# Mean-square reduction of the attention output in mix_out: split-precision matmuls on borrowed stationary buffers

A Trainium2 kernel in raw Bass, reviewed for correctness before it was run.

## The reference

~~~python
import math
import jax, jax.numpy as jnp
from jax import lax
import numpy as np
D_MODEL = 1024
BATCH = 1
SEQ = 2048
DEPTH = 1
CHUNK = 64
N_META = 16
Q_BLOCK = 128
MIX_WIDTH = D_MODEL
EPS = 1e-6
NEG = -1e30
DA_HEADS = 4
DA_WIDTH = MIX_WIDTH // 2
DA_V_DIM = DA_WIDTH // DA_HEADS
DA_HEAD_DIM = DA_V_DIM // 2
DA_QK = DA_HEADS * 2 * DA_HEAD_DIM
MLA_HEADS = 4
MLA_WIDTH = MIX_WIDTH - DA_WIDTH
MLA_V = MLA_WIDTH // MLA_HEADS
MLA_NOPE = 128
MLA_ROPE = 64
MLA_Q_RANK = D_MODEL // 4
MLA_KV_RANK = D_MODEL // 8
ROPE_THETA = 10000.0
IN_SIZES = (DA_QK, DA_QK, DA_WIDTH, MLA_Q_RANK, MLA_KV_RANK, MLA_ROPE)
IN_WIDTH = sum(IN_SIZES)
IN_SPLITS = tuple(int(s) for s in np.cumsum(IN_SIZES)[:-1])
D_FF = 4 * D_MODEL
kernel_name = "hymba_diffattn_mla_sandwich_block"
def _rms(x, g):
    xf = x.astype(jnp.float32)
    y = xf * lax.rsqrt(jnp.mean(xf * xf, axis=-1, keepdims=True) + EPS)
    return (y * g.astype(jnp.float32)).astype(x.dtype)
def _chunk_ids(pos):
    return jnp.where(pos < N_META, 0, (pos - N_META) // CHUNK + 1)
def _chunk_mask(qpos, kpos):
    return _chunk_ids(kpos)[None, :] <= _chunk_ids(qpos)[:, None]
def _sweep_query_blocks(fn, qs, L):
    n_blk = -(-L // Q_BLOCK)
    Lp = n_blk * Q_BLOCK
    def prep(q):
        b, h, _, d = q.shape
        q = jnp.pad(q, ((0, 0), (0, 0), (0, Lp - L), (0, 0)))
        return jnp.moveaxis(q.reshape(b, h, n_blk, Q_BLOCK, d), 2, 0)
    qpos = jnp.arange(Lp, dtype=jnp.int32).reshape(n_blk, Q_BLOCK)
    out = lax.map(lambda a: fn(a[0], *a[1]), (qpos, tuple(prep(q) for q in qs)))
    nb, b, h, qb, dv = out.shape
    out = jnp.moveaxis(out, 0, 2).reshape(b, h, Lp, dv)
    return out[:, :, :L]
def _rope_tables(L):
    inv_freq = 1.0 / (ROPE_THETA ** (jnp.arange(0, MLA_ROPE, 2, dtype=jnp.float32) / MLA_ROPE))
    ang = jnp.arange(L, dtype=jnp.float32)[:, None] * inv_freq[None, :]
    return jnp.cos(ang), jnp.sin(ang)
def _rope(x, cos, sin):
    half = x.shape[-1] // 2
    x1, x2 = x[..., :half], x[..., half:]
    c = cos.astype(x.dtype)
    s = sin.astype(x.dtype)
    return jnp.concatenate([x1 * c - x2 * s, x2 * c + x1 * s], axis=-1)
def _diff_attention(q, k, v, lq1, lk1, lq2, lk2, g_sub, lambda_init):
    B, L, _ = q.shape
    q = q.reshape(B, L, DA_HEADS, 2, DA_HEAD_DIM).transpose(0, 2, 1, 3, 4)
    k = k.reshape(B, L, DA_HEADS, 2, DA_HEAD_DIM).transpose(0, 2, 1, 3, 4)
    q1, q2 = q[..., 0, :], q[..., 1, :]
    k1, k2 = k[..., 0, :], k[..., 1, :]
    v = v.reshape(B, L, DA_HEADS, DA_V_DIM).transpose(0, 2, 1, 3)
    f32 = jnp.float32
    lam = (jnp.exp(jnp.sum(lq1.astype(f32) * lk1.astype(f32)))
           - jnp.exp(jnp.sum(lq2.astype(f32) * lk2.astype(f32))) + lambda_init)
    slopes = 2.0 ** (-8.0 * jnp.arange(1, DA_HEADS + 1, dtype=f32) / DA_HEADS)
    scale = DA_HEAD_DIM ** -0.5
    kpos = jnp.arange(L, dtype=jnp.int32)
    def blk(qp, q1b, q2b):
        mask = _chunk_mask(qp, kpos)
        dist = jnp.abs(qp[:, None] - kpos[None, :]).astype(f32)
        bias = jnp.where(mask[None], -slopes[:, None, None] * dist[None], NEG)
        s1 = jnp.einsum('bhqd,bhkd->bhqk', q1b, k1).astype(f32) * scale + bias
        s2 = jnp.einsum('bhqd,bhkd->bhqk', q2b, k2).astype(f32) * scale + bias
        a = jax.nn.softmax(s1, axis=-1) - lam * jax.nn.softmax(s2, axis=-1)
        return jnp.einsum('bhqk,bhkv->bhqv', a.astype(v.dtype), v)
    o = _sweep_query_blocks(blk, (q1, q2), L)
    o = _rms(o, g_sub) * (1.0 - lambda_init)
    return o.transpose(0, 2, 1, 3).reshape(B, L, DA_WIDTH)
def _mla(cq, ckv, kr, g_q, w_q_up, g_kv, w_kv_up, cos, sin):
    B, L, _ = cq.shape
    q = (_rms(cq, g_q) @ w_q_up).reshape(B, L, MLA_HEADS, MLA_NOPE + MLA_ROPE)
    q_nope = q[..., :MLA_NOPE]
    q_rope = _rope(q[..., MLA_NOPE:], cos[:, None, :], sin[:, None, :])
    kv = (_rms(ckv, g_kv) @ w_kv_up).reshape(B, L, MLA_HEADS, MLA_NOPE + MLA_V)
    k_nope, v = kv[..., :MLA_NOPE], kv[..., MLA_NOPE:]
    k_rope = _rope(kr, cos, sin)
    q = jnp.concatenate([q_nope, q_rope], axis=-1).transpose(0, 2, 1, 3)
    k = jnp.concatenate(
        [k_nope, jnp.broadcast_to(k_rope[:, :, None, :], (B, L, MLA_HEADS, MLA_ROPE))],
        axis=-1).transpose(0, 2, 1, 3)
    v = v.transpose(0, 2, 1, 3)
    scale = (MLA_NOPE + MLA_ROPE) ** -0.5
    kpos = jnp.arange(L, dtype=jnp.int32)
    def blk(qp, qb):
        bias = jnp.where(_chunk_mask(qp, kpos), 0.0, NEG).astype(jnp.float32)
        s = jnp.einsum('bhqd,bhkd->bhqk', qb, k).astype(jnp.float32) * scale + bias
        p = jax.nn.softmax(s, axis=-1)
        return jnp.einsum('bhqk,bhkv->bhqv', p.astype(v.dtype), v)
    o = _sweep_query_blocks(blk, (q,), L)
    return o.transpose(0, 2, 1, 3).reshape(B, L, MLA_WIDTH)
def setup_inputs(seed: int = 0) -> dict:
    key = jax.random.key(seed)
    ks = jax.random.split(key, 24)
    f32 = jnp.float32
    def nrm(k, shape, scale):
        return jax.random.normal(k, shape, f32) * scale
    def gain(k, shape):
        return 1.0 + 0.02 * jax.random.normal(k, shape, f32)
    return {
        "x": nrm(ks[0], (BATCH, SEQ, D_MODEL), 1.0),
        "meta_tokens": nrm(ks[1], (N_META, D_MODEL), 1.0),
        "g_attn_pre": gain(ks[2], (DEPTH, D_MODEL)),
        "w_in": nrm(ks[3], (DEPTH, D_MODEL, IN_WIDTH), D_MODEL ** -0.5),
        "da_lambda_q1": nrm(ks[4], (DEPTH, DA_HEAD_DIM), 0.1),
        "da_lambda_k1": nrm(ks[5], (DEPTH, DA_HEAD_DIM), 0.1),
        "da_lambda_q2": nrm(ks[6], (DEPTH, DA_HEAD_DIM), 0.1),
        "da_lambda_k2": nrm(ks[7], (DEPTH, DA_HEAD_DIM), 0.1),
        "g_da_sub": gain(ks[8], (DEPTH, DA_V_DIM)),
        "g_mla_q": gain(ks[9], (DEPTH, MLA_Q_RANK)),
        "w_mla_q_up": nrm(ks[10], (DEPTH, MLA_Q_RANK, MLA_HEADS * (MLA_NOPE + MLA_ROPE)), MLA_Q_RANK ** -0.5),
        "g_mla_kv": gain(ks[11], (DEPTH, MLA_KV_RANK)),
        "w_mla_kv_up": nrm(ks[12], (DEPTH, MLA_KV_RANK, MLA_HEADS * (MLA_NOPE + MLA_V)), MLA_KV_RANK ** -0.5),
        "w_o": nrm(ks[13], (DEPTH, MIX_WIDTH, D_MODEL), MIX_WIDTH ** -0.5),
        "g_attn_post": gain(ks[14], (DEPTH, D_MODEL)),
        "g_mlp_pre": gain(ks[15], (DEPTH, D_MODEL)),
        "w_ff1": nrm(ks[16], (DEPTH, D_MODEL, D_FF), D_MODEL ** -0.5),
        "w_ff2": nrm(ks[17], (DEPTH, D_FF, D_MODEL), D_FF ** -0.5),
        "g_mlp_post": gain(ks[18], (DEPTH, D_MODEL)),
    }
def reference(x, meta_tokens, g_attn_pre, w_in, da_lambda_q1, da_lambda_k1, da_lambda_q2,
              da_lambda_k2, g_da_sub, g_mla_q, w_mla_q_up, g_mla_kv, w_mla_kv_up, w_o,
              g_attn_post, g_mlp_pre, w_ff1, w_ff2, g_mlp_post):
    B = x.shape[0]
    meta = jnp.broadcast_to(meta_tokens.astype(x.dtype)[None], (B, N_META, D_MODEL))
    h = jnp.concatenate([meta, x], axis=1)
    L = h.shape[1]
    cos, sin = _rope_tables(L)
    for l in range(DEPTH):
        lambda_init = 0.8 - 0.6 * math.exp(-0.3 * l)
        u = _rms(h, g_attn_pre[l])
        proj = u @ w_in[l]
        q_da, k_da, v_da, cq, ckv, kr = jnp.split(proj, IN_SPLITS, axis=-1)
        y_da = _diff_attention(q_da, k_da, v_da, da_lambda_q1[l], da_lambda_k1[l],
                               da_lambda_q2[l], da_lambda_k2[l], g_da_sub[l], lambda_init)
        y_mla = _mla(cq, ckv, kr, g_mla_q[l], w_mla_q_up[l], g_mla_kv[l], w_mla_kv_up[l], cos, sin)
        mix = jnp.concatenate([y_da, y_mla], axis=-1) @ w_o[l]
        h = h + _rms(mix, g_attn_post[l])
        u = _rms(h, g_mlp_pre[l])
        f = jnp.square(jax.nn.relu(u @ w_ff1[l])) @ w_ff2[l]
        h = h + _rms(f, g_mlp_post[l])
    return h[:, N_META:]
_drawn_inputs = setup_inputs
def setup_inputs(seed=0):
    import zlib
    import numpy as np
    out = dict(_drawn_inputs(seed))
    spreads = {}
    factors = {'g_da_sub': 26.389,
     'g_mla_q': 8.0,
     'g_mla_kv': 8.0,
     'g_attn_post': 10.396,
     'g_mlp_pre': 38.593,
     'g_mlp_post': 62.882,
     'da_lambda_k1': 4.626,
     'da_lambda_q2': 4.882}
    for name, (base, spread) in spreads.items():
        noise = np.random.default_rng([zlib.crc32(name.encode()), seed]).standard_normal(out[name].shape)
        drawn = base * np.exp(spread * noise) if base else spread * noise
        out[name] = __import__('jax').numpy.asarray(drawn.astype(out[name].dtype))
    for name, factor in factors.items():
        out[name] = (out[name] * factor).astype(out[name].dtype)
    return out
~~~

## The kernel before

This version passed the check below.

Parts that the change does not touch are left out, as marked.

~~~python
import math
from contextlib import ExitStack
import numpy as np
import concourse.bass as bass
from concourse import mybir
F32 = mybir.dt.float32
F32R = mybir.dt.float32r
ALU = mybir.AluOpType
ACT = mybir.ActivationFunctionType
AX = mybir.AxisListType
P = 128
D = 1024
SEQ = 2048
META = 16
L = SEQ + META
CHUNK = 64
NT = SEQ // P
KD = D // P
EPS = 1e-6
NEG = -1e30
LOWEST = -3.0e38
DA_H, DA_HD, DA_V = 4, 64, 128
MLA_H, NOPE, ROPE, MLA_V = 4, 128, 64, 128
QR, KVR = 256, 128
DFF = 4096
DA_W = DA_H * DA_V
C_Q, C_KV, C_R = 3 * DA_W, 3 * DA_W + QR, 3 * DA_W + QR + KVR
IN_W = C_R + ROPE
LAMBDA_INIT = 0.8 - 0.6 * math.exp(-0.0)
DA_SCALE = DA_HD ** -0.5
MLA_SCALE = (NOPE + ROPE) ** -0.5
TOK_CHUNKS = [(0, META)] + [(META + 512 * i, 512) for i in range(SEQ // 512)]
LP = 2176
U0 = LP - L
R0, RP = 16, 2080
EVEN_CHUNKS = [(0, META + 3 * P)] + [(META + P * t, P * n) for t, n in ((3, 4), (7, 3), (10, 3), (13, 3))]
TILES = [(0, META)] + [(META + P * i, P) for i in range(NT)]
# ... lines 38 to 45 left out
def aligned(nc, ctx, name, shape, dt=F32, side="left"):
    n = math.prod(shape[1:])
    tile = ctx.enter_context(nc.sbuf_tensor(name, [shape[0], n + -n % (P if n >= P else 32)], dt, side=side))[:, 0:n]
    names = ["a", "b", "c", "d"][:len(shape) - 1]
    return tile if len(names) == 1 else tile.rearrange(f"p ({' '.join(names)}) -> p {' '.join(names)}", **dict(zip(names, shape[1:])))
class Memory:
# ... lines 52 to 58 left out
    def ps(self, name, cols=512):
        return self.ctx.enter_context(self.nc.psum_tensor(name, [P, cols], F32))
    def sem(self, name):
        self.sems.append(self.nc.alloc_semaphore(name))
# ... lines 63 to 91 left out
def in_proj(nc, io, scr, u_hi, u_lo, ident, g_col, eps, cv_w, up, shared):
    NM, NQ, FIRST, STEP = 2 * DA_W // P, len(EVEN_CHUNKS), 2, 2
    EARLY = [(q, m) for q in range(NQ) for m in range(FIRST)]
    SLOT = [0, 0, 1, 1, 2, 3, 4, 2, 3, 4]
    AHEAD, SEEN = 6, [sum(c0 < e0 + n for c0, _ in TILES) for e0, n in EVEN_CHUNKS]
    w_hi, w_lo, o_hi, o_lo, stored = shared.w_hi, shared.w_lo, shared.o_hi, shared.o_lo, shared.stored
    with ExitStack() as ctx:
        mem = Memory(nc, ctx, io.used)
        NX = 4
# ... lines 101 to 357 left out
CV_W = 512
CV_FIRST = (0, 2, 3, 1)
CV_C = QR + KVR + ROPE
CV_COLS = [[(0, C_Q, CV_C)], [(0, 2 * DA_W, DA_W)]]
def cv_proj(nc, io, scr, u_hi, u_lo, ident, g_col, eps, cv_w, up, shared, ahead):
    W = CV_W
    NP = 4
    with ExitStack() as ctx:
# ... lines 366 to 389 left out
        N = len(TILES)
        KP = KD // NP
# ... lines 392 to 580 left out
NQF, NR = MLA_H * NOPE, MLA_H * ROPE
WQ = NQF + 2 * NR
UP_Q_LOADS = 4 * (QR // P) + 1
# ... lines 584 to 607 left out
def load_up_weights(sp, io, up, at):
    HALF = ROPE // 2
# ... lines 610 to 626 left out
def mla_up(nc, io, scr, ident, up, ahead, shared):
    KQ = QR // P
    NPC = SEQ // 512
    with ExitStack() as ctx:
        mem = Memory(nc, ctx, io.used)
        NS = UP_OUTS
# ... lines 633 to 647 left out
        NB = 8
# ... lines 649 to 656 left out
        TURN_K, TURN_V = 0, 1 + KQ
# ... lines 658 to 662 left out
        WO_AT = {jobs.index(("rope", piece, 0)): piece - 2 for piece in (2, 3)}
        LAST = 4
# ... lines 665 to 833 left out
UP_OUTS = 8
# ... lines 835 to 851 left out
KEY_PIECES = [(0, GROUP0_W)] + [(GROUP0_W + 512 * q, 512) for q in range(NT // 4 - 1)]
AHEAD_WORDS = LP + 4 * 512 + 4 * DA_HD
# ... lines 854 to 874 left out
def load_first_keys(sp, scr, ahead, g):
    c0, n = KEY_PIECES[g]
    cols = slice(c0, c0 + n)
    for j, src in enumerate((scr.qk_hi, scr.qk_lo)):
        for half in range(2):
            sp.dma_start(f32(ahead.keys[half * 64:half * 64 + 64, j::2, cols]),
                         by_component(src, DA_H, cols)).then_inc(ahead.start_loaded[g], 16)
def load_first_head(sp, io, scr, ahead, g):
    load_first_keys(sp, scr, ahead, g)
# ... lines 884 to 905 left out
def attention(nc, io, scr, ident, ahead, latent):
    H = DA_H
    COMPS = 2
    NG = NT // 4
    scale = DA_SCALE
    with ExitStack() as ctx:
# ... lines 912 to 919 left out
        NPT = 8
        NTB = 3
# ... lines 922 to 929 left out
        NSB = 4
# ... lines 931 to 948 left out
        LATE = len(late.jobs)
        chunks = [(i, c, k0, n) for i in range(NT) for c in range(COMPS) for k0, n in row_chunks(i)]
        NCH = len(chunks)
        tiles_of = lambda g: 1 + 4 * (g + 1)
        NKT = sum(tiles_of(g) for g in range(NG))
        kt_base = [sum(tiles_of(a) for a in range(g)) for g in range(NG)]
        KEY_LOADS = 4
        START_LOADS = 1 + KEY_LOADS
        Q_LOADS = 2
# ... lines 958 to 1025 left out
        PHASES = (((0, 1), ((1, 3),), 0.2, 7), ((2,), ((0, 0), (0, 1)), 0.15, 7), ((3,), ((0, 2),), 0.2, 7))
        SCALE_AFTER, END_AFTER = 2, 5
        STEPS = head_steps()
# ... lines 1029 to 1051 left out
        LATE_AT = {max(3, 2 * j + 4): j for j in range(LATE)}
        LATE_COPY_AT = {n + 2: j for n, j in LATE_AT.items()}
        stage = Programs()
        @stage.sync
        def _(sp):
            def load_keys(h, u):
                for j, src in enumerate((scr.qk_hi, scr.qk_lo)):
                    for half in range(2):
                        sp.dma_start(f32(keys[u][half * 64:half * 64 + 64, j::2, :]),
                                     by_component(src, h + DA_H, slice(0, L))).then_inc(keys_loaded[u], 16)
            def load_bias(h, u):
                sp.dma_start(bias[u][:, :], flat(io.bias[ds(h, 1), :, :])).then_inc(bias_loaded[u], 16)
            def load_latent():
                for j, src in enumerate((scr.c_hi, scr.c_lo)):
                    sp.dma_start(f32(ahead.keys[:, 2 * j:2 * j + 2, :]), src[:, 2:4, :]).then_inc(ahead.latent_loaded, 16)
                sp.dma_start(ahead.bias[:, :], io.bias[DA_H, :, :]).then_inc(ahead.latent_loaded, 16)
            def load_v(h, g):
                cols = ds(h * P, P)
# ... lines 1070 to 1302 left out
class MixStart:
    W_AHEAD = 4
    def __init__(self, nc, mem, ctx, wide, latent):
# ... lines 1306 to 1320 left out
        with ExitStack() as place:
            place.enter_context(nc.psum_tensor("mix_ps_filler", [P, D], F32))
            self.ps_m0 = place.enter_context(nc.psum_tensor("ff_ps_m0", [P, D], F32))
# ... lines 1324 to 1327 left out
def load_mix_w(sp, scr, work, mix, k):
    sp.wait_ge(mix.w_lo_ready, k - 3)
    sp.dma_start(work[:, k % 4], scr.w_vo[k - DA_H]).then_inc(mix.w_loaded[k % 4], 16)
def load_mix_y(sp, scr, mix, t, u):
    sp.dma_start(mix.y[:, u], scr.yT[:, :, ds(t * P, P)].rearrange("f p t -> p f t")).then_inc(mix.y_loaded[u], 16)
def latent_attention(nc, io, scr, ident, work, ahead, mix):
    H = MLA_H
    NG = NT // 4
    scale = MLA_SCALE
    with ExitStack() as ctx:
# ... lines 1338 to 1345 left out
        NPT = 8
        NTB = 3
# ... lines 1348 to 1357 left out
        NSB = 4
# ... lines 1359 to 1374 left out
        NCH = len(chunks)
        tiles_of = lambda g: 1 + 4 * (g + 1)
        NKT = sum(tiles_of(g) for g in range(NG))
        kt_base = [sum(tiles_of(a) for a in range(g)) for g in range(NG)]
        Q_LOADS = 3
# ... lines 1380 to 1403 left out
        SPLITS = {first_chunk(0): [("split_q", 0, 1)], first_chunk(6): [("split_q", 0, 2)],
# ... lines 1405 to 1440 left out
        PHASES = (((0, 1), ((1, 3),), 0.2, 7), ((2,), ((0, 0), (0, 1)), 0.15, 7), ((3,), ((0, 2),), 0.2, 7))
        SCALE_AFTER = 2
        STEPS = head_steps()
# ... lines 1444 to 1466 left out
        def _(sp):
            def load_q(h, pair, u, g):
                load_latent_q(sp, scr, ahead, h, pair, u, g)
            def store(h, g):
                sp.wait_ge(o_copied, NG * h + g + 1)
                sp.dma_start(flat(scr.yT[ds(h + DA_H, 1), :, 512 * g:512 * g + 512]), o_out[:, g % 2]).then_inc(o_stored[g % 2], 16)
            def q_read(h, g):
                sp.wait_ge(q_split, 2 * (NG * h + g) + 2)
# ... lines 1475 to 1497 left out
            for sem in ahead.o_stored:
                sp.wait_ge(sem, 16 * 2 * DA_H)
            head(0, 0, 0)
            with sp.Fori(0, H // 2 - 1) as j:
# ... lines 1502 to 1514 left out
        def _(pool):
# ... lines 1516 to 1519 left out
            pool.wait_ge(scores_read, NCH * H)
            pool.memset(eps[:, :], EPS).then_inc(const_set, 1)
            pool.memset(ones, 1.0 / DA_V).then_inc(const_set, 1)
            pool.wait_ge(w_o_loaded, 32)
            pool.tensor_scalar(g_sub[:, 1:2], g_sub[:, 0:1], 1.0 - LAMBDA_INIT, 1.0, ALU.mult, ALU.mult).then_inc(gain_made, 1)
# ... lines 1525 to 1528 left out
        def _(act):
# ... lines 1530 to 1541 left out
            def out(h, g, **at):
                act.wait_ge(pv_done, NKT * h + kt_base[g] + tiles_of(g))
                if first_head(h) and g < 2:
                    act.wait_ge(ahead.o_stored[g], 16 * 2 * DA_H)
                else:
                    act.wait_ge(o_stored[g % 2], 16 * (2 * h + g // 2))
# ... lines 1548 to 1568 left out
            def last_high(h, g, t, **at):
                high(h, g, t, **at)
                if t == 2:
                    act.wait_ge(scores_ready, NCH * H)
                    act.wait_ge(const_set, 2)
                    act.wait_ge(mix.y_loaded[0], 16)
                    act.activation(sq.rearrange("p (f t) -> p f t", f=DA_H), mix.y[:, 0, 0:DA_H], ACT.Square).then_inc(mix.sq_ready, 1)
                if t == 6:
                    act.wait_ge(mix.mean_ready, 1)
                    act.activation(y_rstd, ps_s[0][:, :], ACT.Ln, bias=eps[:, :]).then_inc(mix.log_ready, 1)
                    act.wait_ge(mix.log_ready, 1)
# ... lines 1580 to 1654 left out
        def _(pe):
# ... lines 1656 to 1698 left out
            def last_turn(h, g, t, u, **at):
                turn(h, g, t, u, **at)
                if t == 4:
                    pe.wait_ge(mix.sq_ready, 1)
                    pe.wait_ge(scores_read, NCH * H)
                    pe.matmul(ps_s[0][:, :], ones, sq, start=True, stop=True).then_inc(mix.mean_ready, 1)
            heads(pe, {"chunk": scores, "turn": turn, "product": product}, {"turn": last_turn})
            pe.wait_ge(mix.y_lo_ready, 1)
# ... lines 1707 to 1710 left out
GROUPS = (16, 16, 8, 8, 8, 8)
FF1_GROUPS = 2
KH = KD // 2
KINDS = ("p1", "p5", "p6", "p3", "p7", "p2", "p4")
SUMS = {"p5": 0, "p6": 1, "p7": 2, "p4": 3}
PIECES = ("c11", "c12", "c21", "c22")
# ... lines 1717 to 1730 left out
class Ring:
    JOBS = {2: 1, 6: 2, 10: 3, 19: 4, 23: 5}
# ... lines 1733 to 1763 left out
def store_sum(sp, scr, ring, g, kind):
    i, slot = {"p5": (0, 0), "p7": (1, 1), "p6": (2, 2), "p4": (3, 0)}[kind]
    sp.wait_ge(ring.t_made, ring.sums_before(g) + 1 + i)
    sp.dma_start(scr.t[g, SUMS[kind]], ring.tile[slot][:, :, :]).then_inc(ring.t_stored, 16)
def load_last_quarter(sp, io, scr, ring, g):
# ... lines 1769 to 1771 left out
    ring.load(sp, quarter(io, scr, g, 1, 0), "sum", g, 3)
    store_sum(sp, scr, ring, g, "p6")
def make_sum(dve, ring, g, i):
    done = ring.sums_before(g)
# ... lines 1776 to 1805 left out
class First:
    def __init__(self, nc, mem, mix):
        self.mv_hi, self.mv_lo, self.st_hi, self.st_lo = {}, {}, {}, {}
        for k in KINDS[:2]:
            self.mv_hi[k], self.mv_lo[k] = (mem.sb(f"ff_mv_{s}_{k}", [P, KH, 512], F32R) for s in ("hi", "lo"))
            self.st_hi[k], self.st_lo[k] = (mem.sb(f"ff_st_{s}_{k}", [P, KH, P], F32R) for s in ("hi", "lo"))
        self.mv_hi_ready, self.mv_lo_ready, self.st_hi_ready, self.st_lo_ready, self.sum_made, self.product_done = (
            mem.sem(f"ff_{s}") for s in ("mv_hi_ready", "mv_lo_ready", "st_hi_ready", "st_lo_ready", "sum_made", "product_done"))
# ... lines 1814 to 1816 left out
        self.ps_x = mem.ps("ff_ps_x0")
        self.ps_r = mem.ps("ff_ps_r")
        mem.ps("ff_ps_m0_place", D)
        self.ps_m = [mix.ps_m0, mem.ps("ff_ps_m1", D)]
    def more_stationary(self, nc, ctx):
        for k in KINDS[2:4]:
            self.st_hi[k], self.st_lo[k] = (aligned(nc, ctx, f"ff_st_{s}_{k}", [P, KH, P], F32R) for s in ("hi", "lo"))
        self.s1, self.s5 = (aligned(nc, ctx, f"ff_{s}", [P, 512]) for s in ("s1", "s5"))
    def more_moving(self, wide):
        for i, k in enumerate(KINDS[2:4]):
            self.mv_hi[k], self.mv_lo[k] = (wide[:, 2 * i + j, 0:4 * 512].rearrange("p (k n) -> p k n", k=KH) for j in range(2))
    def sums(self):
        return {"p5": self.ps_r[:, :], "p6": self.ps_m[0][:, 512:D], "p7": self.ps_m[1][:, 0:512], "p3": self.ps_m[1][:, 512:D]}
    def wait_stored(self, engine, *which):
        for sems in which:
            for sem in sems:
                engine.wait_ge(sem, 16 * NT // 2)
def mix_out(nc, io, scr, work, ident, edge, ring, raw, early, mix):
    with ExitStack() as ctx:
        mem = Memory(nc, ctx, io.used)
        xres, hn = work[:, 0:2], work[:, 2:4]
        w_hi, w_lo = (had + [rest[:, k] for k in range(KD - len(had))] for had, rest in
                      ((had, mem.sb(f"mo_w_{s}", [P, KD - len(had), D], F32R)) for s, had in (("hi", mix.w_hi), ("lo", mix.w_lo))))
        ones = mix.v_raw[:, 2 * KD]
        g_post = mix.o_out[:, :, :].rearrange("p a n -> p (a n)")
        y = mix.y
        y_hi, y_lo = [mix.y_hi, mix.y_hi_second], [mix.y_lo, mem.sb("mo_y_lo", [P, KD, P], F32R)[:, :, :]]
        sq = y_rstd = early.pieces[:, 3 * D:3 * D + DA_H * P]
        h = early.pieces[:, 0:2 * D].rearrange("p (u n) -> p u n", u=2)
        eps = mem.sb("mo_eps", [P, 1])
        g_pre = edge[:, KD:2 * KD]
        u_out = early.pieces[:, 2 * D:3 * D].rearrange("p (k t) -> p k t", k=KD)
        stat = mem.sb("mo_stat", [P, 2, 6])
        ps_r, ps_m = early.ps_r, early.ps_m
        ps_t = mem.ps("mo_ps_t", D)
        const_loaded, const_set = mem.sem("mo_const_loaded"), mem.sem("mo_const_set")
        w_loaded, w_hi_ready, w_lo_ready, y_loaded = mix.w_loaded, mix.w_hi_ready, mix.w_lo_ready, mix.y_loaded
        x_loaded = [mem.sem(f"mo_x_loaded{u}") for u in range(2)]
        sq_ready, mean_ready, y_log_ready, y_rstd_ready, y_normed = mix.sq_ready, mix.mean_ready, mix.log_ready, mix.rstd_ready, mix.normed
        y_hi_ready, y_lo_ready, mix_ready = mix.y_hi_ready, mix.y_lo_ready, mem.sem("mo_mix_ready")
        stat_step = mem.sem("mo_stat_step")
        post_ready, h_ready, hn_ready, hT_ready = (mem.sem(f"mo_{s}_ready") for s in ("post", "h", "hn", "hT"))
        u_ready = mem.sem("mo_u_ready")
        h_stored, u_stored = early.h_stored, early.u_stored
        sums = {k: bank.rearrange("p (k c) -> p k c", k=KH) for k, bank in early.sums().items()}
        def steps(engine, body):
            for s in range(4):
                body(s, s % 2, s // 2, s >= 1, s >= 2, True)
            with engine.Fori(2, FIRST_SUM // 2) as j:
                for u in range(2):
                    body(2 * j + u, u, j, True, True, False)
            for s in range(FIRST_SUM - 1, NT + 2):
                body(s, s % 2, s // 2, s < NT, True, False)
        FIRST_SUM = 9
        QUARTER_AT = (FIRST_SUM, FIRST_SUM + 2, FIRST_SUM + 3)
        QUARTER_TILES = {FIRST_SUM: NT // 4, FIRST_SUM + 2: NT // 2, FIRST_SUM + 3: NT // 2}
        SUM_AT = (FIRST_SUM + 3, FIRST_SUM + 4, FIRST_SUM + 4, FIRST_SUM + 6)
# ... lines 1874 to 1882 left out
        def _(sp):
# ... lines 1884 to 1895 left out
            for n in range(2):
                load_stationary(sp, io, scr, raw, n)
            def body(s, u, nth, prep, post, first):
                if not post:
                    return
                if prep:
                    hold(sp, y_lo_ready, s - 1)
                    load_mix_y(sp, scr, mix, s, u)
# ... lines 1904 to 1911 left out
                if isinstance(s, int) and s == FIRST_SUM + 6:
                    store_sum(sp, scr, ring, 0, "p6")
                if not (isinstance(s, int) and s == 2):
                    store_u(s - 3, 1 - u)
                cols = ds((s - 2) * P, P)
                hold(sp, h_ready, s - 1)
                sp.dma_start(io.out[0, cols, :], h[:, u]).then_inc(h_stored[u], 16)
                if prep:
                    load_x(s, u)
                if isinstance(s, int) and s in QUARTER_AT:
# ... lines 1922 to 1925 left out
                if isinstance(s, int) and s == NT:
                    store_sum(sp, scr, ring, 0, "p4")
                    sp.wait_ge(ring.t_stored, 16 * 4)
                    ring.load(sp, moving_source(io, scr, 0, "p3"), "moving", 0, "p3")
            steps(sp, body)
            for i, kind in ((3, "p2"), (4, "p4")):
# ... lines 1932 to 1935 left out
        def _(pool):
            pool.memset(ones[:, :], 1.0 / DA_V).then_inc(const_set, 1)
            pool.memset(eps[:, :], EPS).then_inc(const_set, 1)
            def body(s, u, nth, prep, post, first):
                if not post:
                    return
                if not first:
                    pool.wait_ge(hT_ready, s - 3)
                pool.wait_ge(stat_step, 6 * (s - 1))
                pool.nop(nofuse=True)
                pool.tensor_scalar(hn[:, u], h[:, u], stat[:, u, 5:6], 1.0, ALU.mult, ALU.mult).then_inc(hn_ready, 1)
            steps(pool, body)
        @stage.scalar
        def _(act):
            act.wait_ge(const_set, 2)
            def split_w(k):
                if k >= 4:
                    act.wait_ge(w_loaded[k % 4], 16)
                act.activation(w_hi[k], work[:, k % 4], ACT.Copy).then_inc(w_hi_ready, 1)
            def split_moving(kind, src):
                act.activation(early.mv_hi[kind][:, :, :], src, ACT.Copy).then_inc(early.mv_hi_ready, 1)
            def split_stationary(kind, src):
                act.activation(early.st_hi[kind][:, :, :], src, ACT.Copy).then_inc(early.st_hi_ready, 1)
            def rstd(src, s, u, at):
                n = 6 * (s - 2) + at
                act.activation(hn[:, u], src, ACT.Square, accum_out=stat[:, u, at:at + 1]).then_inc(stat_step, 1)
                act.wait_ge(stat_step, n + 1)
                act.activation(stat[:, u, at + 1:at + 2], stat[:, u, at:at + 1], ACT.Ln, bias=eps[:, :], scale=1.0 / D).then_inc(stat_step, 1)
                act.wait_ge(stat_step, n + 2)
                act.activation(stat[:, u, at + 2:at + 3], stat[:, u, at + 1:at + 2], ACT.Exp, scale=-0.5).then_inc(stat_step, 1)
            def body(s, u, nth, prep, post, first):
                if post:
                    act.wait_ge(mix_ready, s - 1)
                    rstd(ps_m[u][:, :], s, u, 0)
                if prep:
                    act.wait_ge(y_loaded[u], 16 * nth + 16)
                    act.activation(sq[:, :].rearrange("p (f t) -> p f t", f=DA_H), y[:, u, 0:DA_H], ACT.Square).then_inc(sq_ready, 1)
                if isinstance(s, int) and s == NT + 1:
                    act.wait_ge(ring.t_made, 3)
                    split_moving("p6", ring.tile[2][:, :, :])
                    split_stationary("p6", sums["p6"])
                    act.wait_ge(early.product_done, 1)
                    act.activation(early.s1[:, :], early.ps_x[:, :], ACT.Copy).then_inc(early.s1_taken, 1)
                if post:
                    act.wait_ge(h_ready, s - 1)
                    rstd(h[:, u], s, u, 3)
                if prep:
                    act.wait_ge(mean_ready, s + 1)
                    act.activation(y_rstd[:, :], ps_r[:, :], ACT.Ln, bias=eps[:, :]).then_inc(y_log_ready, 1)
                    act.wait_ge(y_log_ready, s + 1)
                    act.activation(y_rstd[:, :], y_rstd[:, :], ACT.Exp, scale=-0.5).then_inc(y_rstd_ready, 1)
                    act.wait_ge(y_normed, s + 1)
                    act.activation(y_hi[u], y[:, u], ACT.Copy).then_inc(y_hi_ready, 1)
                if isinstance(s, int) and s == 0:
                    for k in range(mix.W_AHEAD, KD):
                        split_w(k)
                if isinstance(s, int) and s == FIRST_SUM + 2:
                    ring.wait_loaded(act, "sum", 0, 0)
                    split_moving("p1", ring.tile[0][:, :, :])
# ... lines 1995 to 2002 left out
                if isinstance(s, int) and s == NT + 1:
                    act.wait_ge(early.product_done, 2)
                    act.activation(early.s5[:, :], ps_m[0][:, 0:512], ACT.Copy).then_inc(early.s5_taken, 1)
                    ring.wait_loaded(act, "moving", 0, "p3")
                    split_moving("p3", ring.tile[0][:, :, :])
                    act.wait_ge(early.sum_made, 4)
                    split_stationary("p3", sums["p3"])
            steps(act, body)
        @stage.vector
        def _(dve):
            def split_w(k):
                dve.wait_ge(w_hi_ready, k + 1)
                dve.tensor_tensor(w_lo[k], work[:, k % 4], f32(w_hi[k]), ALU.subtract).then_inc(w_lo_ready, 1)
            def split_moving(kind, src):
                dve.wait_ge(early.mv_hi_ready, KINDS.index(kind) + 1)
                dve.tensor_tensor(early.mv_lo[kind][:, :, :], src, f32(early.mv_hi[kind][:, :, :]),
                                  ALU.subtract).then_inc(early.mv_lo_ready, 1)
            def split_stationary(kind, src):
                dve.wait_ge(early.st_hi_ready, KINDS.index(kind) + 1)
                dve.tensor_tensor(early.st_lo[kind][:, :, :], src, f32(early.st_hi[kind][:, :, :]),
                                  ALU.subtract).then_inc(early.st_lo_ready, 1)
            def body(s, u, nth, prep, post, first):
                if post:
                    if not first:
                        dve.wait_ge(h_stored[u], 16 * (nth - 1))
                        dve.wait_ge(hn_ready, s - 3)
                    else:
                        dve.wait_ge(const_loaded, 32)
                    dve.wait_ge(stat_step, 6 * (s - 2) + 3)
                    dve.scalar_tensor_tensor(out=h[:, u], in0=ps_m[u][:, :], scalar=stat[:, u, 2:3], in1=g_post[:, :],
                                             op0=ALU.mult, op1=ALU.mult).then_inc(post_ready, 1)
                    dve.wait_ge(x_loaded[u], 16 * nth)
                    dve.wait_ge(post_ready, s - 1)
                    dve.tensor_tensor(h[:, u], h[:, u], xres[:, u], ALU.add).then_inc(h_ready, 1)
                if prep:
                    dve.wait_ge(y_rstd_ready, s + 1)
                    dve.tensor_tensor(y[:, u, 0:DA_H], y[:, u, 0:DA_H], y_rstd[:, :].rearrange("p (f t) -> p f t", f=DA_H),
                                      ALU.mult).then_inc(y_normed, 1)
                    dve.wait_ge(y_hi_ready, s + 1)
                    dve.tensor_tensor(y_lo[u], y[:, u], f32(y_hi[u]), ALU.subtract).then_inc(y_lo_ready, 1)
                if isinstance(s, int) and s == FIRST_SUM + 2:
                    split_moving("p1", ring.tile[0][:, :, :])
                    split_stationary("p1", raw.tile[:, 0, 0, 0:KH])
                for i in range(4):
                    if isinstance(s, int) and s == SUM_AT[i]:
                        make_sum(dve, ring, 0, i)
                if isinstance(s, int) and s == FIRST_SUM + 3:
                    split_moving("p5", ring.tile[0][:, :, :])
                a11, a12, a21, a22 = (raw.tile[:, 0, r, KH * i:KH * i + KH] for r in range(2) for i in range(2))
                if isinstance(s, int) and s == NT:
                    dve.wait_ge(raw.loaded[0], 32)
                    dve.tensor_tensor(sums["p5"], a21, a22, ALU.add).then_inc(early.sum_made, 1)
                    dve.wait_ge(early.sum_made, 1)
                    dve.tensor_tensor(sums["p6"], sums["p5"], a11, ALU.subtract).then_inc(early.sum_made, 1)
                    split_stationary("p5", sums["p5"])
                if isinstance(s, int) and s == NT + 1:
                    split_moving("p6", ring.tile[2][:, :, :])
                    split_stationary("p6", sums["p6"])
                    dve.tensor_tensor(sums["p7"], a11, a21, ALU.subtract).then_inc(early.sum_made, 1)
                    dve.tensor_tensor(sums["p3"], a12, sums["p6"], ALU.subtract).then_inc(early.sum_made, 1)
                    split_moving("p3", ring.tile[0][:, :, :])
                    split_stationary("p3", sums["p3"])
                if post and not (isinstance(s, int) and s == NT + 1):
                    gain_u(dve, s, u, nth)
                if isinstance(s, int) and s == 0:
# ... lines 2068 to 2071 left out
        def _(pe):
            pe.wait_ge(const_set, 2)
            def product(u, half, blocks=range(KD)):
                cols = slice(512 * half, 512 * half + 512)
# ... lines 2076 to 2078 left out
            def first_tile():
                product(1, 1, range(mix.W_AHEAD))
                for k in range(mix.W_AHEAD, KD):
                    pe.wait_ge(w_lo_ready, k + 1)
                    product(1, 0, (k,))
            def first_product(kind, bank, start=True):
                pe.wait_ge(early.mv_lo_ready, KINDS.index(kind) + 1)
                pe.wait_ge(early.st_lo_ready, KINDS.index(kind) + 1)
                for k in range(KH):
                    for i, (w, a) in enumerate(((early.st_hi, early.mv_hi), (early.st_hi, early.mv_lo), (early.st_lo, early.mv_hi))):
                        m = pe.matmul(bank, w[kind][:, k], a[kind][:, k], start=start and k == 0 and i == 0, stop=k == KH - 1 and i == 2,
                                      skip_group_check=True)
                m.then_inc(early.product_done, 1)
            def body(s, u, nth, prep, post, first):
                has_product = not isinstance(s, int) or 1 <= s <= NT
                if has_product:
                    pe.wait_ge(y_lo_ready, s)
                    if not isinstance(s, int) or s >= 3:
                        pe.wait_ge(post_ready, s - 2)
                    if isinstance(s, int) and s == 1:
                        first_tile()
                    else:
                        product(u, 0)
                if prep:
                    pe.wait_ge(sq_ready, s + 1)
                    pe.matmul(ps_r[:, :], ones[:, :], sq[:, :], start=True, stop=True).then_inc(mean_ready, 1)
                if has_product:
                    first = isinstance(s, int) and s == 1
                    product(u, 1, range(mix.W_AHEAD, KD) if first else range(KD)).then_inc(mix_ready, 1)
                if isinstance(s, int) and s == NT + 1:
                    first_product("p1", early.ps_x[:, :])
                    pe.wait_ge(post_ready, NT - 1)
                    first_product("p5", ps_m[0][:, 0:512])
                    pe.wait_ge(early.s1_taken, 1)
                    first_product("p6", early.ps_x[:, :], start=False)
                if post:
                    pe.wait_ge(hn_ready, s - 1)
                    if not (isinstance(s, int) and s == 2):
                        pe.wait_ge(u_ready, s - 2)
                    for k in range(KD):
                        m = pe.transpose(ps_t[:, k * P:(k + 1) * P], hn[:, u, k * P:(k + 1) * P], ident[:, :])
                    m.then_inc(hT_ready, 1)
            steps(pe, body)
    return stage
def mlp(nc, io, scr, ring, raw, early, wide, mixing):
    NFF1 = first_of(FF1_GROUPS)
    PLAIN, SUMMED = first_of(FF1_GROUPS + 1), first_of(len(GROUPS) - 1)
    LAST = first_of(len(GROUPS)) - 1
    with ExitStack() as ctx:
        mem = Memory(nc, ctx, io.used)
        mv_hi, mv_lo, st_hi, st_lo = early.mv_hi, early.mv_lo, early.st_hi, early.st_lo
        mem.sb("ff_st_p6_p3_s1_s5", [P, 4 * KH * P + 2 * 512])
        for k in KINDS[4:]:
            mv_hi[k], mv_lo[k] = (mem.sb(f"ff_mv_{s}_{k}", [P, KH, 512], F32R) for s in ("hi", "lo"))
            st_hi[k], st_lo[k] = (mem.sb(f"ff_st_{s}_{k}", [P, KH, P], F32R) for s in ("hi", "lo"))
        s1, s5 = early.s1, early.s5
        u2, u3 = (mem.sb(f"ff_{s}", [P, 512]) for s in ("u2", "u3"))
        piece = {s: [early.pieces[:, 1024 * i + 512 * u:1024 * i + 512 * u + 512] for u in range(2)] for i, s in enumerate(PIECES)}
        eps = mem.sb("ff_eps", [P, 1])
        sq = mem.sb("ff_sq", [P, 2, 2, 2])
        stat = mem.sb("ff_stat", [P, 2, 3, 2])
        g_post = ring.tile[0][:, 0:2, :]
# ... lines 2141 to 2156 left out
        eps_set, gain_loaded, last_loaded = (mem.sem(f"ff_{s}") for s in ("eps_set", "gain_loaded", "last_loaded"))
        sq_ready, mean_ready, log_ready, rstd_ready, normed = (mem.sem(f"ff_{s}") for s in ("sq_ready", "mean_ready", "log_ready", "rstd_ready", "normed"))
        all_made = len(KINDS) * len(GROUPS)
        NFIN = len(PIECES)
        LAST_ORDER = ("c11", "c12", "c21", "c22")
        LAST_SQUARES = ("c12", "c22", "c11", "c21")
        GAIN_ORDER = ("c12", "c11", "c22", "c21")
# ... lines 2164 to 2168 left out
        def done(kind, n):
            if kind == "p1":
                return 7 * n if n else 1
            if kind == "p4":
                return 7 * n + (8 if n < LAST else 7)
            return 7 * n - 1 + {"p5": 3, "p6": 4, "p3": 5, "p7": 6, "p2": 7}[kind]
        def split_count(kind, n):
            if kind == "p1":
                return 7 * n if n else 1
            if kind == "p4":
                return 7 * n + (8 if n < LAST else 7)
            return 7 * n + {"p5": 2, "p6": 3, "p3": 4, "p7": 5, "p2": 6}[kind]
        def moving_count(kind, g):
            return len(KINDS) * g + KINDS.index(kind) + 1
        def sum_count(kind, n):
            return 4 * n + {"p5": 1, "p7": 2, "p6": 3, "p3": 4}[kind]
        def hid_count(name, n):
            return 4 * n + {"c12": 1, "c22": 2, "c11": 3, "c21": 4}[name]
# ... lines 2187 to 2327 left out
        def _(act):
            def split(kind, n):
                if kind in ps_sum:
                    act.wait_ge(sum_made, sum_count("p3", n))
                else:
                    act.wait_ge(raw.loaded[n % 2], 2 * nth(n))
                if n:
                    act.wait_ge(product_done, done(kind, n - 1))
                act.activation(st_hi[kind][:, :, :], stationary(kind, n % 2), ACT.Copy).then_inc(st_hi_ready, 1)
            def moving(kind, g):
                if (kind, g) == ("p7", 0):
# ... lines 2339 to 2354 left out
            def squares(n, names):
                u = n % 2
                act.wait_ge(mv_lo_ready, all_made)
                for name in names:
# ... lines 2359 to 2364 left out
                    if n == LAST:
                        act.wait_ge(sq_ready, NFIN * (n - SUMMED))
                    elif i >= NFIN:
                        act.wait_ge(sq_ready, i - NFIN + 1)
                    if n >= SUMMED + 2:
                        act.wait_ge(mean_ready, n - SUMMED - 1)
                    act.activation(junk[:, PIECES.index(name), :], piece[name][u], ACT.Square,
                                   accum_out=sq[:, u, half, row:row + 1]).then_inc(sq_ready, 1)
            def rstd(n, r0, r1):
                u, k = n % 2, n - SUMMED + r0
                act.wait_ge(mean_ready, k + 1)
                if n >= SUMMED + 2:
                    act.wait_ge(normed, NFIN * (n - SUMMED - 1))
# ... lines 2378 to 2428 left out
        def _(dve):
            def made_sums(n):
# ... lines 2431 to 2438 left out
                dve.wait_ge(sum_made, sum_count("p5", n))
                dve.tensor_tensor(to["p6"], to["p5"], a11, ALU.subtract).then_inc(sum_made, 1)
                dve.wait_ge(sum_made, sum_count("p6", n))
                dve.tensor_tensor(to["p3"], a12, to["p6"], ALU.subtract).then_inc(sum_made, 1)
            def split(kind, n):
                dve.wait_ge(st_hi_ready, split_count(kind, n))
# ... lines 2445 to 2463 left out
            def mean(n, r0, r1):
                u, k = n % 2, n - SUMMED
                dve.wait_ge(sq_ready, NFIN * k + (2 + r1 if n == LAST else 2 * r1))
                if k >= 2:
                    dve.wait_ge(log_ready, k - 1)
                dve.tensor_tensor(stat[:, u, 0, r0:r1], sq[:, u, 0, r0:r1], sq[:, u, 1, r0:r1], ALU.add).then_inc(mean_ready, 1)
            def scale(n, names, r0, r1):
                u, k = n % 2, n - SUMMED
# ... lines 2472 to 2491 left out
            def first_c12():
                dve.wait_ge(product_done, done("p3", 0))
                dve.wait_ge(u2_taken, 1)
                add("c12", 0, ps_w, u2, c12_made)
            for n in range(LAST + 1):
# ... lines 2497 to 2525 left out
                if n:
                    dve.wait_ge(product_done, done("p3", n))
                    dve.wait_ge(u2_taken, n + 1)
                    add("c12", n, ps_w, u2, c12_made)
# ... lines 2530 to 2608 left out
SCRATCH = {
# ... lines 2610 to 2618 left out
def build(nc, ins, out):
# ... lines 2620 to 2624 left out
    (scr.qk_hi, scr.qk_lo, scr.c_hi, scr.c_lo, scr.v, scr.latent, scr.mq, scr.mqr, scr.w_vo, scr.yT, scr.u, scr.t, scr.hid,
     scr.acc) = (nc.dram_tensor(f"scr_{n}", s, F32).ap() for n, s in SCRATCH.items())
    with ExitStack() as ctx:
        mem = Memory(nc, ctx, io.used)
        ident = mem.sb("ident", [P, P])
        edge = ctx.enter_context(nc.sbuf_tensor("right_edge", [P, 88], F32, side="right"))
# ... lines 2631 to 2723 left out
def constants():
# ... lines 2725 to 2728 left out
    trig_fm = np.ascontiguousarray(np.tile(trig_tm[META:].transpose(2, 1, 0), (2, 1, 1)))
# ... lines 2730 to 2738 left out
INPUTS = ["x", "meta_tokens", "g_attn_pre", "w_in", "da_lambda_q1", "da_lambda_k1", "da_lambda_q2", "da_lambda_k2", "g_da_sub",
          "g_mla_q", "w_mla_q_up", "g_mla_kv", "w_mla_kv_up", "w_o", "g_attn_post", "g_mlp_pre", "w_ff1", "w_ff2", "g_mlp_post"]
COLUMNS = ("g_attn_pre", "g_da_sub", "g_mla_q", "g_mla_kv", "g_mlp_pre")
# ... lines 2742 to 2747 left out
def kernel(**inputs):
# ... lines 2749 to 2752 left out
    ins = [nc.dram_tensor(f"in_{n}", a.shape, mybir.dt.from_np(a.dtype), kind="ExternalInput").ap() for n, a in arrays.items()]
    out = nc.dram_tensor("out", (1, SEQ, D), F32, kind="ExternalOutput").ap()
# ... lines 2755 to 2758 left out
~~~

## The change

In `mix_out`, the per-head mean square of the attention output was one plain fp32 matmul of `ones` against `sq`. The change rounds `sq` to an F32R high part on ScalarE and takes the remainder on VectorE. It then sums both parts with two F32R matmuls accumulating into `ps_r`, which is meant to shorten TensorE's work per tile. To spend no new SBUF, the parts live in the `p3` stationary buffers and the F32R ones in `p6`, which the feed-forward start fills only at `s == NT + 1`.

~~~diff
--- before.py
+++ after.py
@@ -1846,8 +1846,10 @@
         eps = mem.sb("mo_eps", [P, 1])
         g_pre = edge[:, KD:2 * KD]
         u_out = early.pieces[:, 2 * D:3 * D].rearrange("p (k t) -> p k t", k=KD)
         stat = mem.sb("mo_stat", [P, 2, 6])
+        sq_hi, sq_lo, ones_r = early.st_hi["p3"], early.st_lo["p3"], early.st_hi["p6"][:, 0]
+        sq_hi_ready, sq_lo_ready, ones_made = mem.sem("mo_sq_hi_ready"), mem.sem("mo_sq_lo_ready"), mem.sem("mo_ones_made")
         ps_r, ps_m = early.ps_r, early.ps_m
         ps_t = mem.ps("mo_ps_t", D)
         const_loaded, const_set = mem.sem("mo_const_loaded"), mem.sem("mo_const_set")
         w_loaded, w_hi_ready, w_lo_ready, y_loaded = mix.w_loaded, mix.w_hi_ready, mix.w_lo_ready, mix.y_loaded
@@ -1969,8 +1971,13 @@
                     rstd(ps_m[u][:, :], s, u, 0)
                 if prep:
                     act.wait_ge(y_loaded[u], 16 * nth + 16)
                     act.activation(sq[:, :].rearrange("p (f t) -> p f t", f=DA_H), y[:, u, 0:DA_H], ACT.Square).then_inc(sq_ready, 1)
+                    if isinstance(s, int) and s == 1:
+                        act.wait_ge(const_set, 2)
+                        act.activation(ones_r, ones[:, :], ACT.Copy).then_inc(ones_made, 1)
+                    act.wait_ge(sq_ready, s + 1)
+                    act.activation(sq_hi, sq[:, :].rearrange("p (f t) -> p f t", f=DA_H), ACT.Copy).then_inc(sq_hi_ready, 1)
                 if isinstance(s, int) and s == NT + 1:
                     act.wait_ge(ring.t_made, 3)
                     split_moving("p6", ring.tile[2][:, :, :])
                     split_stationary("p6", sums["p6"])
@@ -2021,8 +2028,12 @@
                 dve.wait_ge(early.st_hi_ready, KINDS.index(kind) + 1)
                 dve.tensor_tensor(early.st_lo[kind][:, :, :], src, f32(early.st_hi[kind][:, :, :]),
                                   ALU.subtract).then_inc(early.st_lo_ready, 1)
             def body(s, u, nth, prep, post, first):
+                def square_low():
+                    dve.wait_ge(sq_hi_ready, s)
+                    dve.tensor_tensor(sq_lo, sq[:, :].rearrange("p (f t) -> p f t", f=DA_H),
+                                      f32(sq_hi), ALU.subtract).then_inc(sq_lo_ready, 1)
                 if post:
                     if not first:
                         dve.wait_ge(h_stored[u], 16 * (nth - 1))
                         dve.wait_ge(hn_ready, s - 3)
@@ -2030,11 +2041,15 @@
                         dve.wait_ge(const_loaded, 32)
                     dve.wait_ge(stat_step, 6 * (s - 2) + 3)
                     dve.scalar_tensor_tensor(out=h[:, u], in0=ps_m[u][:, :], scalar=stat[:, u, 2:3], in1=g_post[:, :],
                                              op0=ALU.mult, op1=ALU.mult).then_inc(post_ready, 1)
+                    if prep:
+                        square_low()
                     dve.wait_ge(x_loaded[u], 16 * nth)
                     dve.wait_ge(post_ready, s - 1)
                     dve.tensor_tensor(h[:, u], h[:, u], xres[:, u], ALU.add).then_inc(h_ready, 1)
+                if prep and not post:
+                    square_low()
                 if prep:
                     dve.wait_ge(y_rstd_ready, s + 1)
                     dve.tensor_tensor(y[:, u, 0:DA_H], y[:, u, 0:DA_H], y_rstd[:, :].rearrange("p (f t) -> p f t", f=DA_H),
                                       ALU.mult).then_inc(y_normed, 1)
@@ -2099,10 +2114,13 @@
                         first_tile()
                     else:
                         product(u, 0)
                 if prep:
-                    pe.wait_ge(sq_ready, s + 1)
-                    pe.matmul(ps_r[:, :], ones[:, :], sq[:, :], start=True, stop=True).then_inc(mean_ready, 1)
+                    if isinstance(s, int) and s == 1:
+                        pe.wait_ge(ones_made, 1)
+                    pe.wait_ge(sq_lo_ready, s)
+                    pe.matmul(ps_r[:, :], ones_r, sq_hi, start=True, stop=False)
+                    pe.matmul(ps_r[:, :], ones_r, sq_lo, start=False, stop=True).then_inc(mean_ready, 1)
                 if has_product:
                     first = isinstance(s, int) and s == 1
                     product(u, 1, range(mix.W_AHEAD, KD) if first else range(KD)).then_inc(mix_ready, 1)
                 if isinstance(s, int) and s == NT + 1:
~~~

## The check

The check is the build for the chip, then a run in the instruction-level simulator with its race detector on. The run must end, and the outputs must be finite and agree with the reference within bounds. The ways it can end:

A. it passes
B. a data race: two accesses to the same memory (SBUF, PSUM or DRAM) that nothing orders, a PSUM bank conflict among them
C. a semaphore race: a wait that different increments can meet, or an increment or clear that is not ordered with a wait and can change what the wait sees
D. deadlock or hang: instructions wait on each other for ever, whether the build finds the cycle, the simulator stops, or the run times out
E. NaN or inf turns up in an output or on the way
F. wrong values: finite, but they differ from the reference by more than the check allows
G. a read of memory that was never written or still holds another tile's data, or an access out of bounds
H. the build refuses the kernel: no space, an operand or instruction that the hardware rules do not allow, or a check of the builder such as low-precision accumulation
I. the chip stops the program with an error

## The review, before the run

**Counts.** `prep` holds for s = 1..15, and tile 0 was prepared in `latent_attention`. `sq_ready` therefore enters at 1, and `act.wait_ge(sq_ready, s + 1)` is right. `sq_hi_ready` and `sq_lo_ready` are new and reach s at step s, matching the waits on `s`. The two `square_low()` calls are exclusive: s = 1 takes the second, s = 2..15 the first, and s = 16 and 17 take neither.

**Deadlock.** At step s, ACT makes `sq_hi` before it waits for `h_ready`. DVE's `square_low` sits between `post_ready` and the `h` add, and needs only `mix_ready` s-1 and y(s). SP issues `load_mix_y` for s before its own `hold(sp, h_ready, s - 1)`. No cycle found.

**`sq`, which is also `y_rstd`.** DVE reads it, then `sq_lo_ready`, PE and `mean_ready` follow, and only then does ACT's Ln overwrite it. The next Square follows `act.wait_ge(y_normed, s + 1)`. Safe.

**`sq_hi`/`sq_lo` reuse between trips.** The next ACT write follows `mean_ready` s+1, which covers both matmuls. DVE's next write follows through `sq_hi_ready`. Safe.

**`ps_r`.** One start and one stop cover the same 512 columns, with nothing between on PE. ACT's read ends before the next trip. Safe.

**Numerics.** 1/128 is exact, and high plus low keeps nearly all of fp32. Safe.

**Shapes.** `sq_hi` is [128, 4, 128] against a 2-D `ps_r[:, :]` of 512 columns. The free sizes agree. A builder that compares shapes dimension by dimension would refuse it, a small risk.

**The borrowed buffers: least trust.** `st_*["p6"]`, `st_*["p3"]`, `s1` and `s5` are not made in `First.__init__`. They come from `more_stationary(self, nc, ctx)` with a separate context. `mlp` must then reserve their place again with `mem.sb("ff_st_p6_p3_s1_s5", ...)`. That is the pattern of `ff_ps_m0`, which is allocated inside `with ExitStack() as place`, released, and covered later by `ff_ps_m0_place`.

In the old code everything from `more_stationary` and `more_moving` is first written at `s == NT + 1`. That is after `act.wait_ge(mix_ready, s - 1)` has seen the sixteenth and last product. The `p1` and `p5` buffers, filled earlier, are persistent. This grouping fits memory that overlays tensors dead only after the last product. `more_moving(wide)` openly reuses `wide`.

Sizes point the same way. The inferred words per partition in `mix_out` are:
- ident and edge 216, ring (three tiles) 6144, raw 4096
- `First` 14336, `wide` about 8704, `work` 4096
- `mo_w` 8192, y with ones 2176
- `y_hi` and `y_lo` 4096, `o_out` 1024

That is about 53,080. The Trainium skill's SBUF page gives about 208 KiB usable, or 53,248 words. Another 3072 disjoint words would not fit. The build code is hidden, so this is inference.

If the place is released before `mix_out` allocates, its first tensor, `mo_w_hi`, starts there:
- `st_hi["p6"]` covers words 0..511, in `w_hi[4]`.
- `st_hi["p3"]` covers 1024..1535, in `w_hi[5]`.
- `st_lo["p3"]` covers 1536..2047, also in `w_hi[5]`.

At s = 1 ACT would write `ones_r` and `sq_hi` there. DVE may still be reading `f32(w_hi[k])` in `split_w`, and PE reads `w_hi[4]` and `w_hi[5]` in `first_tile`. ACT's waits there are `y_loaded`, `const_set` and `sq_ready`. None follows `w_lo_ready` or the products, so nothing orders these accesses. The new semaphores guard only the new uses of the bytes, and later products would read squares as weights.

If `more_stationary` instead runs after `mix_out` is called, the new top-level lookup `early.st_hi["p3"]` fails at build. If it is disjoint and earlier, the change is sound: the last borrowed read precedes `mean_ready` 16, and the p6/p3 splits come later.

Chances: A 0.28, B 0.52, C 0.02, D 0.02, E 0.01, F 0.05, G 0.02, H 0.07, I 0.01.

Forecast: B.

## The result

The version failed with a data race.

~~~text
RaceCondition: Single-core race (core 0)
WRITE(ff_st_hi_p6) without proper synchronization with prior op READ(mo_w_hi) which is DVE instruction #2089, but this WRITE is only synchronized with DVE instructions through #2088.
Prior Instruction I-16488 : DVE TensorTensor wait:S[mo_w_hi_ready]>=5 out=[dt.float32r@mo_w_lo_set:[[4096, 128], [1, 1024]]] in=[dt.float32@work_set:[[4096, 128], [1, 1024]], dt.float32@mo_w_hi_set:[[4096, 128], [1, 1024]]] op=AluOpType.subtract  update:S[mo_w_lo_ready]++1
Current Instruction I-12285 : ACT Activation wait:S[mo_const_set]>=2 out=[dt.float32r@ff_st_hi_p6_set:[[512, 128], [1, 128]]] in=[dt.float32@ml_v_raw_set+2048:[[2176, 128], [1, 128]], 0, 1, 0] func=ActivationFunctionType.Copy  update:S[mo_ones_made]++1
~~~

## The repair

A later version passed the same check. Against the failing version:

~~~diff
--- before.py
+++ after.py
@@ -1817,18 +1817,19 @@
         self.ps_x = mem.ps("ff_ps_x0")
         self.ps_r = mem.ps("ff_ps_r")
         mem.ps("ff_ps_m0_place", D)
         self.ps_m = [mix.ps_m0, mem.ps("ff_ps_m1", D)]
     def more_stationary(self, nc, ctx):
         for k in KINDS[2:4]:
             self.st_hi[k], self.st_lo[k] = (aligned(nc, ctx, f"ff_st_{s}_{k}", [P, KH, P], F32R) for s in ("hi", "lo"))
         self.s1, self.s5 = (aligned(nc, ctx, f"ff_{s}", [P, 512]) for s in ("s1", "s5"))
     def more_moving(self, wide):
+        self.ones = wide[:, 0, SEQ:SEQ + P]
         for i, k in enumerate(KINDS[2:4]):
             self.mv_hi[k], self.mv_lo[k] = (wide[:, 2 * i + j, 0:4 * 512].rearrange("p (k n) -> p k n", k=KH) for j in range(2))
     def sums(self):
         return {"p5": self.ps_r[:, :], "p6": self.ps_m[0][:, 512:D], "p7": self.ps_m[1][:, 0:512], "p3": self.ps_m[1][:, 512:D]}
     def wait_stored(self, engine, *which):
         for sems in which:
             for sem in sems:
                 engine.wait_ge(sem, 16 * NT // 2)
 def mix_out(nc, io, scr, work, ident, edge, ring, raw, early, mix):
@@ -1841,19 +1842,19 @@
         g_post = mix.o_out[:, :, :].rearrange("p a n -> p (a n)")
         y = mix.y
         y_hi, y_lo = [mix.y_hi, mix.y_hi_second], [mix.y_lo, mem.sb("mo_y_lo", [P, KD, P], F32R)[:, :, :]]
         sq = y_rstd = early.pieces[:, 3 * D:3 * D + DA_H * P]
         h = early.pieces[:, 0:2 * D].rearrange("p (u n) -> p u n", u=2)
         eps = mem.sb("mo_eps", [P, 1])
         g_pre = edge[:, KD:2 * KD]
         u_out = early.pieces[:, 2 * D:3 * D].rearrange("p (k t) -> p k t", k=KD)
         stat = mem.sb("mo_stat", [P, 2, 6])
-        sq_hi, sq_lo, ones_r = early.st_hi["p3"], early.st_lo["p3"], early.st_hi["p6"][:, 0]
+        sq_hi, sq_lo, ones_r = early.st_hi["p5"], early.st_lo["p5"], early.ones
         sq_hi_ready, sq_lo_ready, ones_made = mem.sem("mo_sq_hi_ready"), mem.sem("mo_sq_lo_ready"), mem.sem("mo_ones_made")
         ps_r, ps_m = early.ps_r, early.ps_m
         ps_t = mem.ps("mo_ps_t", D)
         const_loaded, const_set = mem.sem("mo_const_loaded"), mem.sem("mo_const_set")
         w_loaded, w_hi_ready, w_lo_ready, y_loaded = mix.w_loaded, mix.w_hi_ready, mix.w_lo_ready, mix.y_loaded
         x_loaded = [mem.sem(f"mo_x_loaded{u}") for u in range(2)]
         sq_ready, mean_ready, y_log_ready, y_rstd_ready, y_normed = mix.sq_ready, mix.mean_ready, mix.log_ready, mix.rstd_ready, mix.normed
         y_hi_ready, y_lo_ready, mix_ready = mix.y_hi_ready, mix.y_lo_ready, mem.sem("mo_mix_ready")
         stat_step = mem.sem("mo_stat_step")
~~~

## Which parts matter

Each of these was run through the same check:

- only the part of the repair at lines 1826 to 1826 (from `for i, k in enumerate(KINDS[2:4]):`) of the failing version: failed with a data race, as before

## Why

The fault is the choice of buffers in `sq_hi, sq_lo, ones_r = early.st_hi["p3"], early.st_lo["p3"], early.st_hi["p6"][:, 0]`. At least the `p6` buffer is not separate memory while `mix_out` runs. The message reports a write to `ff_st_hi_p6` conflicting with a read of `mo_w_hi`, so the two names share bytes.

The printed code shows how. `First.__init__` makes only `KINDS[:2]`, that is `p1` and `p5`. The `p6` and `p3` stationary buffers, `s1` and `s5` come from `more_stationary(self, nc, ctx)` with a context passed in. `mlp` then reserves their place again with `mem.sb("ff_st_p6_p3_s1_s5", [P, 4 * KH * P + 2 * 512])`, its first SBUF allocation. The first SBUF allocation of `mix_out` is `mo_w_hi`. Before the change this overlay was safe. The first write to `p6` or `p3` came at `s == NT + 1`, after `act.wait_ge(mix_ready, s - 1)` had seen all 16 products.

The message can be matched to the lines:
- The prior DVE operation waits for `S[mo_w_hi_ready]>=5`, which is `dve.wait_ge(w_hi_ready, k + 1)` with k = 4. It is `split_w(4)`, reading all 1024 words of the first block of `mo_w_hi`, which is `w_hi[4]`.
- The current operation is `act.activation(ones_r, ones[:, :], ACT.Copy).then_inc(ones_made, 1)`, at s = 1. It writes 128 words at the start of `ff_st_hi_p6`.

In ACT's order, `split_w(4)` at s = 0 fills `w_hi[4]`. At s = 1 ACT waits for `y_loaded` and `const_set`, then writes the ones. None of these waits follows DVE's read. ACT is known to follow DVE only through #2088, and the read is #2089.

The missing wait is only the first symptom. A wait on `w_lo_ready` before the copy would order the reported pair (not run), but the ones would still lie in `w_hi[4]` while later tiles use the weights. Such a wait would silence this report and leave the damage.

The decisive line of the repair is `sq_hi, sq_lo, ones_r = early.st_hi["p5"], early.st_lo["p5"], early.ones`. It cures the fault by giving the values bytes that are idle:
- The `p5` buffers are persistent and are first filled for the feed-forward start around `s == NT`. The last squares belong to s = 15. ACT's wait for `mean_ready` 16 covers both matmuls that read them. DVE's later write to `st_lo["p5"]` follows through `st_hi_ready`.
- `p1` would not have served, since it is split at `FIRST_SUM + 2`, which is 11.
- `self.ones = wide[:, 0, SEQ:SEQ + P]` takes words 2048 to 2175 of a row of `wide`. The moving pieces use only `0:4 * 512`, so they never touch these words.

The run of parts agrees. Adding `self.ones` alone failed with a data race as before, because nothing uses it then. It is needed only to define the name that the decisive line reads. The decisive line alone was not run. By the code it would lack `early.ones`.

The evidence does not settle whether the `p3` buffers overlapped `mo_w_hi` too. The message names only `p6`. If both places start together, all 3072 words of the `p6`, `p3`, `s1` and `s5` buffers lie inside the 4096 words of `mo_w_hi`. Moving `ones_r` alone was not run.

## On a chip

Yes: by the code and the shared bytes in the message, ACT's ones would replace part of `w_hi[4]`, so later products would use 1/128 (the value of `ones`) in place of rounded weights, whether or not DVE's read came first. The Trainium skill's architecture overview also calls unsynchronised access to the same memory a real hazard. No run on a chip is shown, and no comparison of this version's outputs is shown.

## The review in hindsight

The review was right, and named the exact pair: `st_hi["p6"]` "covers words 0..511, in `w_hi[4]`", written at s = 1 while DVE "may still be reading `f32(w_hi[k])` in `split_w`".

The deciding step was to ask where the borrowed names were allocated, and not only who uses them. It saw that `p6` and `p3` come from `more_stationary` and not from `First.__init__`. It saw that `mlp` reserves their place again, and that `mo_w_hi` is the first allocation of `mix_out`. It then listed ACT's waits at s = 1 and found none that follows `w_lo_ready` or the products.

The word count of "about 53,080" is weaker support, since several of its sizes are inferred. The placeholder in `mlp` carries the argument without it. The small risk given to the [128, 4, 128] operand against a 2-D `ps_r` is closed by the repair, which keeps that shape and passes.

## What to carry to other kernels

When a change borrows an existing buffer earlier than its first use, find where that buffer is allocated and which other tensors hold the same bytes at that time. A buffer whose place is reserved again later by a filler allocation may be an overlay whose safety depends on its late first write. New semaphores that order only the new uses do not protect the other tensor. If that tensor is still live, move the data, because a wait for the reported access alone would order that pair and still destroy the contents.
